# A change to a kernel

A Trainium2 kernel in Tile. Each change is traced through the code before it is run; then its result is given, and at the end why.

## The inputs

From the reference program:

~~~python
D_MODEL = 1024
BATCH = 1
SEQ = 512
DEPTH = 2
ROPE_BASE = 10000.0
NORM_EPS = 1e-6
MLA_HEADS = D_MODEL // 128
MLA_QK_NOPE = 128
MLA_QK_ROPE = 64
MLA_V_DIM = 128
MLA_Q_LORA = 3 * D_MODEL // 8
MLA_KV_LORA = D_MODEL // 8
ATTN_Q_BLOCK = 128
POOL_WINDOWS = (2, 4, 8, 16)
POOL_GROUPS = len(POOL_WINDOWS)
POOL_GROUP_DIM = D_MODEL // POOL_GROUPS
MIX_A = MLA_HEADS * MLA_V_DIM
MIX_B = POOL_GROUPS * POOL_GROUP_DIM
EVEN_MIX = MIX_A + MIX_B
EVEN_SPLITS = (MLA_Q_LORA, MLA_Q_LORA + MLA_KV_LORA, MLA_Q_LORA + MLA_KV_LORA + MLA_QK_ROPE,
               MLA_Q_LORA + MLA_KV_LORA + MLA_QK_ROPE + MIX_B)
EVEN_IN = EVEN_SPLITS[-1] + EVEN_MIX
RET_HEADS = D_MODEL // 256
RET_DK = 256
RET_DV = 512
RET_CHUNK = 128
RET_QK = RET_HEADS * RET_DK
RET_V = RET_HEADS * RET_DV
ODD_IN = 2 * RET_QK + 2 * RET_V
N_EVEN = (DEPTH + 1) // 2
N_ODD = DEPTH // 2
kernel_name = 'hybrid_mla_pool_retention_encoder'
_drawn_inputs = setup_inputs
def setup_inputs(seed: int = 0) -> dict:
    key = jax.random.key(seed)
    ks = jax.random.split(key, 24)
    f32 = jnp.float32
    nrm = lambda k, shape, scale: jax.random.normal(k, shape, f32) * scale
    gain = lambda k, shape: 1.0 + 0.05 * jax.random.normal(k, shape, f32)
    x = jax.random.normal(ks[0], (BATCH, SEQ, D_MODEL), f32)
    positions = (jnp.arange(SEQ, dtype=jnp.int32)[None, :]
                 + jax.random.randint(ks[1], (BATCH, 1), 0, 4096, dtype=jnp.int32))
    base_decay = jnp.log(2.0 ** (5.0 + jnp.arange(RET_HEADS, dtype=f32)) - 1.0)
    return {
        'x': x,
        'positions': positions,
        'a_norm_g': gain(ks[2], (N_EVEN, D_MODEL)),
        'a_w_in': nrm(ks[3], (N_EVEN, D_MODEL, EVEN_IN), D_MODEL ** -0.5),
        'a_q_norm_g': gain(ks[4], (N_EVEN, MLA_Q_LORA)),
        'a_w_uq': nrm(ks[5], (N_EVEN, MLA_Q_LORA, MLA_HEADS * (MLA_QK_NOPE + MLA_QK_ROPE)), MLA_Q_LORA ** -0.5),
        'a_kv_norm_g': gain(ks[6], (N_EVEN, MLA_KV_LORA)),
        'a_w_ukv': nrm(ks[7], (N_EVEN, MLA_KV_LORA, MLA_HEADS * (MLA_QK_NOPE + MLA_V_DIM)), MLA_KV_LORA ** -0.5),
        'a_pool_w': nrm(ks[8], (N_EVEN, POOL_GROUPS, POOL_GROUP_DIM, POOL_GROUP_DIM), POOL_GROUP_DIM ** -0.5),
        'a_pool_scale': 1.0 + 0.1 * jax.random.normal(ks[9], (N_EVEN, MIX_B), f32),
        'a_w_out': nrm(ks[10], (N_EVEN, EVEN_MIX, D_MODEL), EVEN_MIX ** -0.5),
        'r_norm_g': gain(ks[11], (N_ODD, D_MODEL)),
        'r_w_in': nrm(ks[12], (N_ODD, D_MODEL, ODD_IN), D_MODEL ** -0.5),
        'r_decay_fwd': base_decay[None, :] + 0.1 * jax.random.normal(ks[13], (N_ODD, RET_HEADS), f32),
        'r_decay_bwd': base_decay[None, :] + 0.1 * jax.random.normal(ks[14], (N_ODD, RET_HEADS), f32),
        'r_gn_g': gain(ks[15], (N_ODD, RET_V)),
        'r_w_out': nrm(ks[16], (N_ODD, RET_V, D_MODEL), RET_V ** -0.5),
        'final_norm_g': gain(ks[17], (D_MODEL,)),
    }
def setup_inputs(seed=0):
    import zlib
    import numpy as np
    out = dict(_drawn_inputs(seed))
    spreads = {}
    factors = {'a_q_norm_g': 8.0,
     'a_kv_norm_g': 8.0,
     'a_pool_scale': 5.135,
     'r_norm_g': 3.182,
     'r_gn_g': 6.355}
    for name, (base, spread) in spreads.items():
        noise = np.random.default_rng([zlib.crc32(name.encode()), seed]).standard_normal(out[name].shape)
        drawn = base * np.exp(spread * noise) if base else spread * noise
        out[name] = __import__('jax').numpy.asarray(drawn.astype(out[name].dtype))
    for name, factor in factors.items():
        out[name] = (out[name] * factor).astype(out[name].dtype)
    return out
~~~

## The kernel

This version passes the check below.

~~~python
import math
from contextlib import ExitStack
import numpy as np
import concourse.bass as bass
import concourse.tile as tile
from concourse import mybir
from concourse._compat import with_exitstack
from concourse.masks import make_identity
F32 = mybir.dt.float32
F32R = mybir.dt.float32r
I32 = mybir.dt.int32
I16 = mybir.dt.int16
AF = mybir.ActivationFunctionType
ALU = mybir.AluOpType
AX = mybir.AxisListType
P = 128
T = 512
DM = 1024
EPS = 1e-6
TWO_PI = 2.0 * math.pi
INV_2PI = 1.0 / TWO_PI
PIECES = (6.28125, 0.0019378662109375, -2.562999725341797e-06, 3.968374073792802e-09)
RND = 12582912.0
PI_LO = 3.1415925
WINDOWS = (2, 4, 8, 16)
PAD = 16
QN, KVN, PSC, RN, GN = 0, 3, 4, 12, 20
NVEC = 36
@with_exitstack
def trunk(ctx: ExitStack, tc: tile.TileContext, x, positions, a_norm_g, a_w_in, a_q_norm_g, a_w_uq,
          a_kv_norm_g, a_w_ukv, a_pool_w, a_pool_scale, a_w_out, r_norm_g, r_w_in, r_decay_fwd,
          r_decay_bwd, r_gn_g, r_w_out, final_norm_g, freqs, edges, out):
    nc = tc.nc
    sb = ctx.enter_context(tc.tile_pool(name="sb", bufs=1))
    ps = ctx.enter_context(tc.tile_pool(name="ps", bufs=1, space=bass.MemoryType.PSUM))
    count = [0]
    BUFS = {"hT": 16, "xT": 8, "y": 8, "V": 8, "qk": 8, "pt": 8, "t": 8, "l1": 13,
            "raw": 3, "wH": 3, "wL": 3, "sm": 24}
    PBUFS = {"mm": 4, "sc": 2, "tr": 2}
    def S(tag, shape=(P, T), dt=F32):
        count[0] += 1
        return sb.tile(list(shape), dt, tag=tag, name=f"{tag}_{count[0]}", bufs=BUFS[tag])
    def C(name, shape, dt=F32):
        return sb.tile(list(shape), dt, tag=name, name=name, bufs=1)
    def PS(tag):
        count[0] += 1
        return ps.tile([P, T], F32, tag=tag, name=f"{tag}_{count[0]}", bufs=PBUFS[tag])
    mm = nc.tensor.matmul
    act = nc.scalar.activation
    V = nc.vector
    G = nc.gpsimd
    pin = tc.keep_in_program_order
    def f(ap):
        return ap.bitcast(F32)
    def mm3(pt, lH, lL, rH, rL, st, sp, pin=False):
        i = mm(pt, lhsT=lH, rhs=rH, start=st, stop=False)
        if pin:
            tc.keep_in_program_order(i)
        mm(pt, lhsT=lH, rhs=rL, start=False, stop=False)
        mm(pt, lhsT=lL, rhs=rH, start=False, stop=sp)
    def split(src, tag):
        h = S(tag, dt=F32R)
        l = S(tag, dt=F32R)
        nc.scalar.copy(h, src)
        V.tensor_sub(l, src, f(h))
        return h, l
    def wunit(src, *dims):
        return wsplit(*wload(src, *dims))
    def wload(src, *dims):
        n = int(np.prod(dims))
        names = "abc"[:len(dims)]
        pat = f"p ({' '.join(names)}) -> p {' '.join(names)}"
        kw = dict(zip(names, dims))
        raw = S("raw", (P, 1024))
        rv = raw[:, :n].rearrange(pat, **kw) if len(dims) > 1 else raw[:, :n]
        if isinstance(src, list):
            for i, one in enumerate(src):
                nc.sync.dma_start(rv[:, :, i], one)
        else:
            nc.sync.dma_start(rv, src)
        return raw, n, pat, kw, len(dims)
    def wsplit(raw, n, pat, kw, nd, cuts=1, then=lambda i: i):
        h = S("wH", (P, 1024), F32R)
        l = S("wL", (P, 1024), F32R)
        for i in range(cuts):
            c = slice(i * n // cuts, (i + 1) * n // cuts)
            then(nc.scalar.copy(h[:, c], raw[:, c]))
            then(V.tensor_sub(l[:, c], raw[:, c], f(h[:, c])))
        if nd > 1:
            return h[:, :n].rearrange(pat, **kw), l[:, :n].rearrange(pat, **kw)
        return h[:, :n], l[:, :n]
    w_in = a_w_in[0]
    vrow0 = S("t")[:8, :P]
    nc.scalar.dma_start(vrow0, a_norm_g.rearrange("o (k p) -> (o k) p", p=P))
    xt = [[None] * 4 for _ in range(4)]
    def load_x(q):
        for i in range(2):
            v = S("l1").rearrange("p (t n) -> p t n", t=2)
            nc.sync.dma_start(v, x[0, i * 256:(i + 1) * 256, q * 256:(q + 1) * 256]
                              .rearrange("(t p) n -> p t n", p=P))
            xt[2 * i][q] = v[:, 0]
            xt[2 * i + 1][q] = v[:, 1]
    def w_cols(w, c0):
        return wunit(w[:, c0:c0 + P].rearrange("(k p) n -> p k n", p=P), 8, P)
    raws = []
    def load_pair(q):
        load_x(q)
        raws.append(wload(w_in[q * 256:(q + 1) * 256, 0:384].rearrange("(k p) n -> p k n", p=P), 2, 384))
    for q in range(3):
        load_pair(q)
    zero = S("t", dt=F32R)
    G.memset(f(zero), 0.0)
    warm = PS("sc")
    for i in range(6):
        mm(warm, lhsT=zero[:, 0:P], rhs=zero, start=True, stop=True)
    ident = C("ident", (P, P))
    make_identity(nc, ident)
    ones = C("ones", (P, P), F32R)
    G.memset(f(ones), 1.0)
    mhalf = C("mhalf", (P, 4))
    G.memset(mhalf, -0.5)
    vps = PS("tr")
    nc.tensor.transpose(vps[:, :8], vrow0, ident[:8, :8])
    cols0 = C("cols0", (P, 8))
    pin(V.tensor_copy(cols0, vps[:, :8]))
    cols = C("cols", (P, NVEC))
    def col(i):
        return cols[:, i:i + 1]
    def pow_mhalf(sums, scale):
        v = S("sm", (P, 4))
        V.tensor_scalar(out=v, in0=sums, scalar1=scale, scalar2=EPS, op0=ALU.mult, op1=ALU.add)
        r = S("sm", (P, 4))
        G.tensor_tensor(out=r, in0=v, in1=mhalf, op=ALU.pow)
        return r
    def token_sums(sq):
        h, l = split(sq, "t")
        pt = PS("tr")
        tc.keep_in_program_order(mm(pt, lhsT=ones, rhs=h, start=True, stop=False))
        mm(pt, lhsT=ones, rhs=l, start=False, stop=True)
        sums = S("sm", (P, 4))
        junk = S("t")
        for t in range(4):
            tk = slice(t * P, (t + 1) * P)
            V.scalar_tensor_tensor(out=junk[:, tk], in0=pt[:, tk], scalar=1.0, in1=ident, op0=ALU.mult,
                                   op1=ALU.mult, accum_out=sums[:, t:t + 1])
        return sums
    def bcast(r, scale=1.0):
        if scale != 1.0:
            rs = S("sm", (P, 4))
            V.tensor_scalar(out=rs, in0=r, scalar1=scale, scalar2=1.0, op0=ALU.mult, op1=ALU.mult)
            r = rs
        rh = S("sm", (P, 4), F32R)
        V.tensor_copy(rh, r)
        rl = S("sm", (P, 4))
        V.tensor_sub(rl, r, f(rh))
        dh = S("t", dt=F32R)
        dl = S("t", dt=F32R)
        for t in range(4):
            tk = slice(t * P, (t + 1) * P)
            V.tensor_scalar(out=dh[:, tk], in0=ident, scalar1=f(rh)[:, t:t + 1], scalar2=1.0,
                            op0=ALU.mult, op1=ALU.mult)
            act(dl[:, tk], ident, AF.Copy, scale=rl[:, t:t + 1])
        pt = PS("tr")
        tc.keep_in_program_order(mm(pt, lhsT=ones, rhs=dh, start=True, stop=False))
        mm(pt, lhsT=ones, rhs=dl, start=False, stop=True)
        return pt
    later = []
    def tick(n):
        for _ in range(min(n, len(later))):
            later.pop(0)()
    def tables(ci, sgn, tag, work):
        r, k, kh, c, s = S(work), S(work), S(work), S(tag), S(tag)
        def ts(out, a, s1, s2, o0, o1):
            later.append(lambda: V.tensor_scalar(out=out, in0=a, scalar1=s1, scalar2=s2, op0=o0, op1=o1))
        def stt(out, a, sc, b, o1=ALU.add):
            later.append(lambda: V.scalar_tensor_tensor(out=out, in0=a, scalar=sc, in1=b, op0=ALU.mult, op1=o1))
        later.append(lambda: pin(V.tensor_scalar(out=r, in0=posf, scalar1=fq[:, ci:ci + 1], scalar2=1.0,
                                                 op0=ALU.mult, op1=ALU.mult)))
        ts(k, r, INV_2PI, RND, ALU.mult, ALU.add)
        ts(k, k, RND, 1.0, ALU.subtract, ALU.mult)
        ts(kh, k, 1.0 / 4096.0, RND, ALU.mult, ALU.add)
        ts(kh, kh, RND, 4096.0, ALU.subtract, ALU.mult)
        stt(k, kh, -1.0, k)
        for part in (kh, k):
            for pc in PIECES[:3]:
                stt(r, part, -pc, r)
        stt(k, kh, 1.0, k)
        stt(r, k, -PIECES[3], r)
        ts(k, r, INV_2PI, RND, ALU.mult, ALU.add)
        ts(k, k, RND, 1.0, ALU.subtract, ALU.mult)
        for pc in PIECES:
            stt(r, k, -pc, r)
        ts(r, r, PI_LO, -PI_LO, ALU.min, ALU.max)
        later.append(lambda: act(s, r, AF.Sin, scale=sgn))
        stt(k, r, -1.0, r, ALU.min)
        later.append(lambda: act(c, k, AF.Sin, bias=fq[:, 3:4]))
        return c, s
    hH, hL, xT = [], [], []
    held = [PS("mm") for _ in range(3)]
    def x_pair(q):
        pts = []
        for k in (2 * q, 2 * q + 1):
            pt = PS(("tr", "tr", "sc", "sc")[k % 4])
            for t in range(4):
                nc.tensor.transpose(pt[:, t * P:(t + 1) * P], xt[t][q][:, (k % 2) * P:(k % 2 + 1) * P], ident)
            h = S("hT", dt=F32R)
            l = S("hT", dt=F32R)
            pin(act(h, pt, AF.Copy, scale=cols0[:, k:k + 1]))
            pin(V.scalar_tensor_tensor(out=l, in0=pt, scalar=cols0[:, k:k + 1], in1=f(h), op0=ALU.mult,
                                       op1=ALU.subtract))
            hH.append(h)
            hL.append(l)
            pts.append(pt)
        u = wsplit(*raws[q], cuts=2, then=pin)
        xT.extend([S("xT"), S("xT")])
        pin(nc.scalar.copy(xT[-2], pts[0]))
        pin(V.tensor_copy(xT[-1], pts[1]))
        return u
    us = [x_pair(0)]
    load_pair(3)
    fq = C("fq", (P, 4))
    nc.sync.dma_start(fq, freqs)
    posf = C("posf", (P, T))
    posi = S("V", dt=I32)
    nc.sync.dma_start(posi, positions[0].partition_broadcast(P))
    for q in range(4):
        if q < 3:
            us.append(x_pair(q + 1))
        uH, uL = us[q]
        for k in (2 * q, 2 * q + 1):
            for m in range(3):
                ms = slice(m * P, (m + 1) * P)
                mm3(held[m], uH[:, k % 2, ms], uL[:, k % 2, ms], hH[k], hL[k], k == 0, k == 7)
    pin(V.tensor_copy(posf, posi))
    vrow = S("t")[:NVEC, :P]
    for src, at, n in ((a_q_norm_g, QN, 3), (a_kv_norm_g, KVN, 1),
                       (a_pool_scale, PSC, 8), (r_norm_g, RN, 8), (r_gn_g, GN, 16)):
        nc.sync.dma_start(vrow[at:at + n, :], src.rearrange("o (k p) -> (o k) p", p=P))
    edge = C("edge", (P, 64))
    nc.sync.dma_start(edge, edges.partition_broadcast(P))
    dec = C("dec", (P, 8))
    nc.sync.dma_start(dec[:, 0:4], r_decay_fwd[0].partition_broadcast(P))
    nc.sync.dma_start(dec[:, 4:8], r_decay_bwd[0].partition_broadcast(P))
    vps = PS("tr")
    nc.tensor.transpose(vps[:, :NVEC], vrow, ident[:NVEC, :NVEC])
    V.tensor_copy(cols, vps[:, :NVEC])
    def gemm_T(w, c0, nm, evac, hH, hL):
        for m in range(nm):
            uH, uL = w_cols(w, c0 + m * P)
            pt = PS("mm")
            for k in range(8):
                mm3(pt, uH[:, k], uL[:, k], hH[k], hL[k], k == 0, k == 7)
            evac(m, pt)
            tick(2)
    cq = []
    def keep_R(m, pt):
        c = S("y")
        V.tensor_mul(c, pt, R)
        cq.append(c)
    ssq = C("ssq", (P, 16))
    for q in range(4):
        for t in range(4):
            junk = S("t")
            act(junk[:, 0:256], xt[t][q], AF.Square, accum_out=ssq[:, 4 * t + q:4 * t + q + 1])
    ss = S("sm", (P, 4))
    V.tensor_reduce(out=ss, in_=ssq.rearrange("p (t q) -> p t q", q=4), axis=AX.X, op=ALU.add)
    R = C("R", (P, T))
    rp = bcast(pow_mhalf(ss, 1.0 / DM))
    nc.scalar.copy(R, rp)
    for m in range(3):
        keep_R(m, held[m])
    gemm_T(w_in, 384, 1, keep_R, hH, hL)
    raw = S("raw", (P, 1024))
    r3 = raw[:, 0:512].rearrange("p (k n) -> p k n", k=8)
    nc.sync.dma_start(r3, w_in[:, 512:576].rearrange("(k p) n -> p k n", p=P))
    u = S("wH", (P, 1024), F32R)
    u3 = u.rearrange("p (k n) -> p k n", k=8)
    nc.scalar.copy(u3[:, :, 0:64], r3)
    V.tensor_sub(u3[:, :, 64:128], r3, f(u3[:, :, 0:64]))
    krp = PS("mm")
    for k in range(8):
        mm(krp, lhsT=u3[:, k], rhs=hH[k], start=k == 0, stop=False)
        mm(krp, lhsT=u3[:, k], rhs=hL[k], start=False, stop=k == 7)
    def rope_rows(pt, c, s):
        raw = S("t")
        sw = S("t")
        t1 = S("t")
        nc.scalar.copy(raw, pt)
        for b in range(4):
            o = b ^ 1
            nc.sync.dma_start(sw[b * 32:(b + 1) * 32], raw[o * 32:(o + 1) * 32])
        V.tensor_mul(t1, raw, c)
        V.tensor_mul(sw, sw, s)
        V.tensor_add(t1, t1, sw)
        return t1
    kr = S("y")
    low = S("t")
    nc.scalar.copy(low[0:64], krp[64:128])
    V.tensor_add(low[0:64], krp[0:64], low[0:64])
    V.tensor_mul(kr[0:64], low[0:64], R[0:64])
    nc.scalar.copy(kr[64:128], kr[0:64])
    def norm_T(cs, n, gcol, scale):
        sq = S("t")
        act(sq, cs[0], AF.Square)
        for c in cs[1:]:
            s2 = S("t")
            act(s2, c, AF.Square)
            V.tensor_add(sq, sq, s2)
        yield
        r = pow_mhalf(token_sums(sq), 1.0 / n)
        yield
        rb = bcast(r, scale)
        H, L = [], []
        for i, c in enumerate(cs):
            t = S("t")
            V.scalar_tensor_tensor(out=t, in0=c, scalar=col(gcol + i), in1=rb, op0=ALU.mult, op1=ALU.mult)
            h, l = split(t, "l1")
            H.append(h)
            L.append(l)
        yield H, L
    GATE = 1600
    gp = C("gp", (P, 2, T))
    def gate_in(mt):
        def ev(m, pt):
            V.tensor_mul(gp[:, mt % 2], pt, R)
        gemm_T(w_in, GATE + mt * P, 1, ev, hH, hL)
    def gate_pair():
        act(gp, gp, AF.Silu)
    POOL = 576
    W = T + 2 * PAD
    plu = {}
    def pool_in(gi):
        w = WINDOWS[gi]
        left = w // 2
        right = w - 1 - left
        dd = []
        def pool_ev(m, pt):
            u = S("pt", (P, W))
            G.memset(u[:, 0:PAD], 0.0)
            G.memset(u[:, PAD + T:], 0.0)
            V.tensor_mul(u[:, PAD:PAD + T], pt, R)
            cur, n, step = u, W, 1
            while step < w:
                nx = S("pt", (P, W))
                n -= step
                V.tensor_add(nx[:, 0:n], cur[:, 0:n], cur[:, step:step + n])
                cur = nx
                step *= 2
            at = PAD - left
            V.tensor_mul(cur[:, at:at + left], cur[:, at:at + left], edge[:, gi * 16:gi * 16 + left])
            if right:
                V.tensor_mul(cur[:, at + T - right:at + T], cur[:, at + T - right:at + T],
                             edge[:, gi * 16 + 8:gi * 16 + 8 + right])
            d = S("t")
            V.scalar_tensor_tensor(out=d, in0=cur[:, at:at + T], scalar=1.0 / w, in1=u[:, PAD:PAD + T],
                                   op0=ALU.mult, op1=ALU.subtract)
            dd.append(split(d, "qk"))
        gemm_T(w_in, POOL + gi * 256, 2, pool_ev, hH, hL)
        if gi % 2 == 0:
            plu[0] = wunit(a_pool_w[0, gi:gi + 2].rearrange("g (k p) n -> p (g k) n", p=P), 4, 256)
        return dd
    def pool_out(gi, dd, ytag, gated=False):
        plus = plu[0]
        res = []
        if not gated:
            gate_in(8 + gi * 2)
            gate_in(9 + gi * 2)
        gate_pair()
        for m in range(2):
            pt = PS("mm")
            for k in range(2):
                ms = slice(m * P, (m + 1) * P)
                mm3(pt, plus[0][:, (gi % 2) * 2 + k, ms], plus[1][:, (gi % 2) * 2 + k, ms],
                    dd[k][0], dd[k][1], k == 0, k == 1)
            y = S("t")
            V.scalar_tensor_tensor(out=y, in0=pt, scalar=col(PSC + gi * 2 + m), in1=gp[:, m],
                                   op0=ALU.mult, op1=ALU.mult)
            res.append(split(y, ytag))
        return res
    norms = [norm_T(cq[0:3], 384, QN, 192.0 ** -0.5), norm_T(cq[3:4], 128, KVN, 1.0)]
    for n in norms:
        next(n)
    dd = pool_in(0)
    for n in norms:
        next(n)
    gate_in(8)
    (qnH, qnL), (kvH, kvL) = [next(n) for n in norms]
    kvH, kvL = kvH[0], kvL[0]
    gate_in(9)
    ys = pool_out(0, dd, "y", True)
    uq = a_w_uq[0].rearrange("(k p) (h c) -> p k h c", p=P, c=192)
    ukv = a_w_ukv[0].rearrange("p (h c) -> p h c", c=256)
    wout = a_w_out[0]
    def w_out_quarter(kq, ys, evac):
        for mp in range(4):
            uH, uL = wunit(wout[kq * 512:(kq + 1) * 512, mp * 256:(mp + 1) * 256]
                           .rearrange("(k p) n -> p k n", p=P), 4, 256)
            for m2 in range(2):
                pt = PS("mm")
                for k in range(4):
                    mm3(pt, uH[:, k, m2 * P:(m2 + 1) * P], uL[:, k, m2 * P:(m2 + 1) * P],
                        ys[k][0], ys[k][1], k == 0, k == 3)
                evac(mp * 2 + m2, pt)
                tick(3)
    def add_xT(m, pt):
        V.tensor_add(xT[m], pt, xT[m])
    def values(g4):
        uH, uL = wunit(ukv[:, g4 * 4:(g4 + 1) * 4, 128:256], 4, P)
        uH = uH.rearrange("p a b -> p (a b)")
        uL = uL.rearrange("p a b -> p (a b)")
        vH, vL = [], []
        for t in range(4):
            pt = PS("mm")
            tk = slice(t * P, (t + 1) * P)
            mm3(pt, kvH[:, tk], kvL[:, tk], uH, uL, True, True)
            h, l = split(pt, "V")
            vH.append(h)
            vL.append(l)
        return vH, vL
    def q_rope(pair):
        uH, uL = wunit([uq[:, :, 2 * pair + i, 128:192] for i in range(2)], 3, 2, 64)
        pt = PS("mm")
        for k in range(3):
            mm3(pt, uH[:, k].rearrange("p a b -> p (a b)"), uL[:, k].rearrange("p a b -> p (a b)"),
                qnH[k], qnL[k], k == 0, k == 2)
        q = rope_rows(pt, CA, SA)
        s0 = S("l1", dt=F32R)
        s1 = S("l1", dt=F32R)
        nc.scalar.copy(s0[0:64], q[0:64])
        V.tensor_sub(s0[64:128], q[0:64], f(s0[0:64]))
        nc.scalar.copy(s1[64:128], q[64:128])
        V.tensor_sub(s1[0:64], q[64:128], f(s1[64:128]))
        return s0, s1
    knu = {}
    def qk_nope(h):
        uH, uL = wunit(uq[:, :, h, 0:128], 3, P)
        pt = PS("mm")
        for k in range(3):
            mm3(pt, uH[:, k], uL[:, k], qnH[k], qnL[k], k == 0, k == 2)
        q = split(pt, "qk")
        if h % 2 == 0:
            knu[0] = wunit(ukv[:, h:h + 2, 0:128], 2, P)
        uH, uL = knu[0]
        pt = PS("mm")
        mm3(pt, uH[:, h % 2], uL[:, h % 2], kvH, kvL, True, True)
        return q, split(pt, "qk")
    def scores(q, k, st):
        es = []
        for t in range(4):
            tk = slice(t * P, (t + 1) * P)
            pt = PS("sc")
            mm3(pt, q[0][:, tk], q[1][:, tk], k[0], k[1], True, False)
            mm(pt, lhsT=st[:, tk], rhs=KH, start=False, stop=False)
            mm(pt, lhsT=st[:, tk], rhs=KL, start=False, stop=True)
            mx = S("sm", (P, 4))
            V.tensor_reduce(out=mx[:, 0:1], in_=pt, axis=AX.X, op=ALU.max, negate=True)
            e = S("t")
            act(e, pt, AF.Exp, bias=mx[:, 0:1], accum_out=mx[:, 1:2])
            V.reciprocal(mx[:, 2:3], mx[:, 1:2])
            if t % 2:
                act(e, e, AF.Copy, scale=mx[:, 2:3])
            else:
                V.tensor_scalar_mul(e, e, mx[:, 2:3])
            es.append(e)
        return es
    def probs_T(es):
        pH, pL = [], []
        for j in range(4):
            pt = PS("tr")
            for t in range(4):
                nc.tensor.transpose(pt[:, t * P:(t + 1) * P], es[t][:, j * P:(j + 1) * P], ident)
            h, l = split(pt, "pt")
            pH.append(h)
            pL.append(l)
        return pH, pL
    def head_out(pp, vv, hc, g):
        pH, pL = pp
        pt = PS("mm")
        cs = slice(hc * P, (hc + 1) * P)
        for j in range(4):
            mm3(pt, vv[0][j][:, cs], vv[1][j][:, cs], pH[j], pL[j], j == 0, j == 3)
        y = S("t")
        V.tensor_mul(y, pt, g)
        return split(y, "y")
    CA, SA = tables(0, fq[:, 2:3], "l1", "V")
    ys += pool_out(1, pool_in(1), "y")
    w_out_quarter(2, ys, add_xT)
    tick(99)
    kq = rope_rows(kr, CA, SA)
    KH, KL = split(kq, "l1")
    vv = values(0)
    st = q_rope(0)
    qk = qk_nope(0)
    ys = []
    prev = None
    gate_in(0)
    for h in range(8):
        es = scores(qk[0], qk[1], st[h % 2])
        if prev is not None:
            ys.append(head_out(*prev))
        if h == 4:
            vv = values(1)
        if h < 7:
            qk = qk_nope(h + 1)
        if h < 7:
            gate_in(h + 1)
        if h % 2 == 0:
            gate_pair()
        if h == 4:
            w_out_quarter(0, ys, add_xT)
            ys = []
        if h % 2 == 0 and h < 6:
            nst = q_rope(h // 2 + 1)
        if h % 2 == 1:
            st = nst
        prev = (probs_T(es), vv, h % 4, gp[:, h % 2])
    dd2 = pool_in(2)
    ys.append(head_out(*prev))
    ys2 = pool_out(2, dd2, "V") + pool_out(3, pool_in(3), "V")
    cosr, sinr = tables(1, 1.0, "l1", "qk")
    w_out_quarter(1, ys, add_xT)
    tick(99)
    na = S("sm", (P, 8))
    V.scalar_tensor_tensor(out=na, in0=dec, scalar=-1.0, in1=dec, op0=ALU.mult, op1=ALU.min)
    ex = S("sm", (P, 8))
    act(ex, na, AF.Exp)
    den = S("sm", (P, 8))
    V.tensor_scalar(out=den, in0=ex, scalar1=2.0, scalar2=1.0, op0=ALU.add, op1=ALU.mult)
    V.reciprocal(den, den)
    z = S("sm", (P, 8))
    V.tensor_mul(z, ex, den)
    z2 = S("sm", (P, 8))
    V.tensor_mul(z2, z, z)
    acc8 = S("sm", (P, 8))
    V.tensor_scalar(out=acc8, in0=z2, scalar1=1.0 / 19, scalar2=1.0 / 17, op0=ALU.mult, op1=ALU.add)
    for n in range(15, 0, -2):
        V.tensor_mul(acc8, acc8, z2)
        V.tensor_scalar(out=acc8, in0=acc8, scalar1=1.0 / n, scalar2=1.0, op0=ALU.add, op1=ALU.mult)
    V.tensor_mul(acc8, acc8, z)
    lg = C("lg", (P, 8))
    V.tensor_scalar(out=lg, in0=dec, scalar1=0.0, scalar2=1.0, op0=ALU.min, op1=ALU.mult)
    V.scalar_tensor_tensor(out=lg, in0=acc8, scalar=-2.0, in1=lg, op0=ALU.mult, op1=ALU.add)
    nlb = C("nlb", (P, 8))
    V.tensor_scalar(out=nlb, in0=lg, scalar1=-1.0, scalar2=1.0, op0=ALU.mult, op1=ALU.mult)
    E = T + 3 * P
    idx = S("l1", (P, 1024), I16)[:, :E]
    idi = S("raw", (P, 1024), I32)[:, :E]
    G.iota(idi, pattern=[[1, E]], base=-3 * P, channel_multiplier=-1)
    G.tensor_copy(idx, idi)
    h2H, h2L = [None] * 8, [None] * 8
    sqs = S("l1")
    def close_layer(m, pt):
        V.tensor_add(xT[m], pt, xT[m])
        h = S("hT", dt=F32R)
        l = S("hT", dt=F32R)
        act(h, xT[m], AF.Copy, scale=col(RN + m))
        V.scalar_tensor_tensor(out=l, in0=xT[m], scalar=col(RN + m), in1=f(h), op0=ALU.mult, op1=ALU.subtract)
        h2H[m], h2L[m] = h, l
    w_out_quarter(3, ys2, close_layer)
    def decay(h):
        e = gp.rearrange("p a b -> p (a b)")[:, :E]
        V.tensor_scalar(out=e, in0=idx, scalar1=nlb[:, 4 + h:5 + h], scalar2=1.0, op0=ALU.mult, op1=ALU.mult)
        V.scalar_tensor_tensor(out=e, in0=idx, scalar=lg[:, h:h + 1], in1=e, op0=ALU.mult, op1=ALU.min)
        act(e, e, AF.Exp)
        return [e[:, (3 - j) * P:(3 - j) * P + T] for j in range(4)]
    wr = r_w_in[0]
    wo = r_w_out[0]
    acc = [[None] * 2 for _ in range(4)]
    def acc_in(hf):
        pts = [PS(tag) for tag in ("tr", "tr", "sc", "sc")]
        for t in range(4):
            for k in range(4):
                nc.tensor.transpose(pts[t][:, k * P:(k + 1) * P], xT[hf * 4 + k][:, t * P:(t + 1) * P], ident)
        return pts
    def acc_set(hf, pts):
        for t in range(4):
            a = S("xT")
            nc.scalar.copy(a, pts[t])
            acc[t][hf] = a
    def qk_gemm(c0, n=2):
        pts = []
        gemm_T(wr, c0, n, lambda m, pt: pts.append(pt), h2H, h2L)
        return pts
    def rope_pair(pts):
        a, b, c, d = S("t"), S("t"), S("t"), S("t")
        V.tensor_mul(a, pts[0], cosr)
        V.tensor_mul(c, pts[0], sinr)
        V.tensor_mul(b, pts[1], sinr)
        V.tensor_mul(d, pts[1], cosr)
        V.tensor_sub(a, a, b)
        V.tensor_add(c, c, d)
        return split(a, "qk"), split(c, "qk")
    def r_values(h):
        pts = [PS("mm") for _ in range(4)]
        for kp in range(4):
            uH, uL = wunit(wr[kp * 256:(kp + 1) * 256, 2048 + h * T:2048 + (h + 1) * T]
                           .rearrange("(k p) n -> p k n", p=P), 2, T)
            for k2 in range(2):
                k = kp * 2 + k2
                for t in range(4):
                    tk = slice(t * P, (t + 1) * P)
                    mm3(pts[t], h2H[k][:, tk], h2L[k][:, tk], uH[:, k2], uL[:, k2], k == 0, k == 7)
        vH, vL = [], []
        for t in range(4):
            v = S("t")
            sm = S("sm", (P, 4))
            act(v, pts[t], AF.Copy, scale=r2[:, t:t + 1], accum_out=sm[:, 0:1])
            V.tensor_scalar(out=sm[:, 1:2], in0=sm[:, 0:1], scalar1=-1.0 / T, scalar2=1.0, op0=ALU.mult, op1=ALU.mult)
            hh = S("V", dt=F32R)
            ll = S("V", dt=F32R)
            act(hh, v, AF.Identity, bias=sm[:, 1:2])
            V.scalar_tensor_tensor(out=ll, in0=v, scalar=sm[:, 1:2], in1=f(hh), op0=ALU.add, op1=ALU.subtract)
            vH.append(hh)
            vL.append(ll)
        return vH, vL
    def r_scores(q, k, ds):
        sH, sL = [], []
        for j in range(4):
            tk = slice(j * P, (j + 1) * P)
            pt = PS("sc")
            for i in range(2):
                mm3(pt, k[i][0][:, tk], k[i][1][:, tk], q[i][0], q[i][1], i == 0, i == 1)
            s = S("t")
            V.scalar_tensor_tensor(out=s, in0=pt, scalar=0.0625, in1=ds[j], op0=ALU.mult, op1=ALU.mult)
            a, b = split(s, "pt")
            sH.append(a)
            sL.append(b)
        return sH, sL
    def r_gates(h, m0=0, n=4):
        gs = []
        def ev(m, pt):
            t = S("t")
            V.tensor_mul(t, pt, R)
            g = S("l1")
            act(g, t, AF.Silu)
            gs.append(g)
        gemm_T(wr, 4096 + h * T + m0 * P, n, ev, h2H, h2L)
        return gs
    def r_head_out(h, vv, ss, gs, ytag):
        ys = []
        sq = None
        for m in range(4):
            ms = slice(m * P, (m + 1) * P)
            pt = PS("mm")
            for j in range(4):
                mm3(pt, vv[0][j][:, ms], vv[1][j][:, ms], ss[0][j], ss[1][j], j == 0, j == 3)
            t = S("t")
            act(t, pt, AF.Square)
            if sq is None:
                sq = t
            else:
                V.tensor_add(sq, sq, t)
            y = S("t")
            V.scalar_tensor_tensor(out=y, in0=pt, scalar=col(GN + h * 4 + m), in1=gs[m], op0=ALU.mult, op1=ALU.mult)
            ys.append(split(y, ytag))
        return ys, sq
    def r_out(h, ys, rs, last=False, mid=None):
        for hf in range(2):
            us = [wunit(wo[h * T + i * 256:h * T + (i + 1) * 256, hf * T:(hf + 1) * T]
                        .rearrange("(k p) n -> p k n", p=P), 2, T) for i in range(2)]
            for t in range(4):
                tk = slice(t * P, (t + 1) * P)
                n = 2 if last and hf == 1 and t == 3 else 1
                for c in range(n):
                    cs = slice(c * T // n, (c + 1) * T // n)
                    pt = PS("mm")
                    for k in range(4):
                        mm3(pt[:, :T // n], ys[k][0][:, tk], ys[k][1][:, tk], us[k // 2][0][:, k % 2, cs],
                            us[k // 2][1][:, k % 2, cs], k == 0, k == 3)
                    if mid and hf == 0 and t == 0:
                        mid()
                    a = acc[t][hf][:, cs]
                    V.scalar_tensor_tensor(out=a, in0=pt[:, :T // n], scalar=rs[:, t:t + 1], in1=a,
                                           op0=ALU.mult, op1=ALU.add)
                    if last:
                        finish(t, hf, c, n)
    fsum = C("fsum", (P, 12))
    gF = []
    scaled = {}
    mean = {}
    def finish(t, hf, c, n):
        cs = slice(c * T // n, (c + 1) * T // n)
        a = acc[t][hf][:, cs]
        junk = S("t")
        at = 8 + c if n > 1 else hf * 4 + t
        act(junk[:, cs], a, AF.Square, accum_out=fsum[:, at:at + 1])
        if c == 0:
            scaled[t, hf] = S("t")
        V.tensor_mul(scaled[t, hf][:, cs], a, gF[hf][:, cs])
        if hf == 0:
            mean[t] = S("sm", (P, 4))
            V.tensor_scalar(out=mean[t][:, 0:1], in0=fsum[:, at:at + 1], scalar1=1.0 / DM, scalar2=EPS,
                            op0=ALU.mult, op1=ALU.add)
            return
        V.scalar_tensor_tensor(out=mean[t][:, 0:1], in0=fsum[:, at:at + 1], scalar=1.0 / DM, in1=mean[t][:, 0:1],
                               op0=ALU.mult, op1=ALU.add)
        if c == n - 1:
            scale_out(t)
    def scale_out(t):
        s1 = mean[t]
        G.tensor_tensor(out=s1[:, 2:3], in0=s1[:, 0:1], in1=mhalf[:, 0:1], op=ALU.pow)
        for i in range(2):
            b = scaled[t, i]
            if t < 3:
                G.tensor_scalar(out=b, in0=b, scalar1=s1[:, 2:3], scalar2=1.0, op0=ALU.mult, op1=ALU.mult)
            elif i == 0:
                V.tensor_scalar_mul(b, b, s1[:, 2:3])
            else:
                act(b, b, AF.Copy, scale=s1[:, 2:3])
            nc.sync.dma_start(out[0, t * P:(t + 1) * P, i * T:(i + 1) * T], b)
    pend = None
    for h in range(4):
        if h == 0:
            pts = acc_in(0)
            pq = qk_gemm(0, 1)
            act(sqs, xT[0], AF.Square)
            for m in range(1, 8):
                t = S("t")
                act(t, xT[m], AF.Square)
                V.tensor_add(sqs, sqs, t)
            acc_set(0, pts)
            pq += qk_gemm(P, 1)
            r2 = pow_mhalf(token_sums(sqs), 1.0 / DM)
            pk = qk_gemm(1024, 1)
            rp = bcast(r2)
            nc.scalar.copy(R, rp)
            V.tensor_mul(cosr, cosr, R)
            V.tensor_mul(sinr, sinr, R)
        else:
            pq = qk_gemm(h * 256)
            pk = qk_gemm(1024 + h * 256, 1)
            pend.append(pow_mhalf(token_sums(psq), 1.0 / T))
        q = rope_pair(pq)
        k = rope_pair(pk + qk_gemm(1024 + h * 256 + P, 1))
        if h == 0:
            acc_set(1, acc_in(1))
        if pend is not None and h < 3:
            r_out(*pend)
        ds = decay(h)
        if h == 0:
            gs = r_gates(h, 0, 2)
        vv = r_values(h)
        ss = r_scores(q, k, ds)
        gs = gs + r_gates(h, 2, 2) if h == 0 else r_gates(h)
        ys, sq = r_head_out(h, vv, ss, gs, "y" if h < 3 else "hT")
        if h == 3:
            for i in range(2):
                gt = S("l1")
                nc.scalar.dma_start(gt, final_norm_g[i * T:(i + 1) * T].partition_broadcast(P))
                gF.append(gt)
            own = []
            r_out(*pend, mid=lambda: own.append(pow_mhalf(token_sums(sq), 1.0 / T)))
            r_out(h, ys, own[0], last=True)
        pend, psq = [h, ys], sq
_INS = ['x', 'positions', 'a_norm_g', 'a_w_in', 'a_q_norm_g', 'a_w_uq', 'a_kv_norm_g', 'a_w_ukv',
        'a_pool_w', 'a_pool_scale', 'a_w_out', 'r_norm_g', 'r_w_in', 'r_decay_fwd', 'r_decay_bwd',
        'r_gn_g', 'r_w_out', 'final_norm_g']
def _constants():
    def inv(dim):
        e = (np.arange(0, dim, 2, dtype=np.float32) / np.float32(dim)).astype(np.float64)
        return (np.float32(1.0) / np.power(10000.0, e).astype(np.float32)).astype(np.float32)
    p = np.arange(P)
    freqs = np.stack([inv(64)[p % 32], inv(256)[p], np.where(p % 64 < 32, -1.0, 1.0),
                      np.full(P, math.pi / 2)], axis=1).astype(np.float32)
    edges = np.ones((4, 2, 8), np.float32)
    for g, w in enumerate(WINDOWS):
        left = w // 2
        right = w - 1 - left
        for i in range(left):
            edges[g, 0, i] = w / (i + right + 1)
        for i in range(right):
            edges[g, 1, i] = w / (left + right - i)
    return freqs, edges.reshape(64)
def kernel(**inputs):
    import concourse.bacc as _bacc
    from concourse.bass_utils import run_bass_kernel_spmd as _run
    nc = _bacc.Bacc("TRN2", target_bir_lowering=False, num_devices=1)
    arrays, args = {}, []
    given = {n: np.ascontiguousarray(inputs[n]) for n in _INS}
    given['freqs'], given['edges'] = _constants()
    for name, a in given.items():
        arrays[f"in_{name}_dram"] = a
        args.append(nc.dram_tensor(f"in_{name}_dram", a.shape, mybir.dt.from_np(a.dtype), kind="ExternalInput").ap())
    args.append(nc.dram_tensor("out_0_dram", (1, T, DM), F32, kind="ExternalOutput").ap())
    with tile.TileContext(nc) as tc:
        trunk(tc, *args)
    r = _run(nc, [arrays], core_ids=[0])
    return r.results[0]["out_0_dram"]
~~~

## The check

Each version is built for the chip and then run in the instruction-level simulator with its race detector on. The run must end, and the outputs must be finite and agree with the reference within bounds. A version can fail by a data race, a semaphore race, a deadlock, NaN or inf, wrong values, a read of memory that it has not written, or a refusal by the build. The simulator fills memory that was never written with NaN and refuses most reads of bytes that still belong to an earlier tile. Tile gives a tile its slot at its first write; tiles of one tag take their slots in the order in which the code first writes them, while other ready work may be reordered; a deadlock over slots is found when the kernel is built.

## Change 1, to the kernel above

~~~diff
--- before.py
+++ after.py
@@ -34,8 +34,8 @@
     sb = ctx.enter_context(tc.tile_pool(name="sb", bufs=1))
     ps = ctx.enter_context(tc.tile_pool(name="ps", bufs=1, space=bass.MemoryType.PSUM))
     count = [0]
-    BUFS = {"hT": 16, "xT": 8, "y": 8, "V": 8, "qk": 8, "pt": 8, "t": 8, "l1": 13,
-            "raw": 3, "wH": 3, "wL": 3, "sm": 24}
+    BUFS = {"hT": 16, "xT": 8, "y": 8, "V": 8, "qk": 8, "pt": 8, "t": 10, "l1": 12,
+            "raw": 4, "wH": 3, "wL": 3, "sm": 24}
     PBUFS = {"mm": 4, "sc": 2, "tr": 2}
     def S(tag, shape=(P, T), dt=F32):
         count[0] += 1
~~~

### Trace

1. The diff has one hunk, the `BUFS` table.
   - `"t"`: 8 to 10 slots of 2048 bytes per partition.
   - `"l1"`: 13 to 12 slots of 2048 bytes.
   - `"raw"`: 3 to 4 slots of 4096 bytes.
   - PSUM tags, shapes, indices and instructions stay as they were.

2. Does SBUF still hold everything? Growth is 4096 - 2048 + 4096 = 6144 bytes.
   - hT is 32768; xT, y, V and qk are 4 * 16384 = 65536; pt is 8 * 544 * 4 = 17408. Subtotal 115712.
   - t is 20480, l1 24576, raw 16384, and wH and wL 24576 together. Subtotal 201728.
   - sm is 24 * 32 = 768, giving 202496.
   - Single tiles rounded up to 32 bytes: ident 512, ones 512, mhalf 32, cols0 32, cols 160, fq 32, posf 2048, edge 256, dec 32, ssq 64, R 2048, gp 4096, lg 32, nlb 32, fsum 64. Sum 9952.
   - The total is 212448. The Trainium skill's SBUF page gives 224 KiB less 16 KiB of descriptor scratch, about 208 KiB usable. The sum fits with only a few hundred bytes over, a thin margin but on the right side.

3. Do the extra `t` and `raw` slots create a hazard? Both tags only gain slots. `raw` has a DMA writer or iota and readers in the split or copy; a fourth slot lets one more load run ahead. Neither tag loses a tile that it could hold before.

4. The first use of `l1` is `load_x`: two tiles for each of four q, 8 in all. Their last readers are the transposes and `act(junk[:, 0:256], xt[t][q], AF.Square, ...)`. The next `l1` tiles are from `split(t, "l1")` in `norm_T`: 6 for q and 2 for kv. Four slots are free at once, and the squares release the other eight without needing any norm output. This phase closes at 12.

5. Which `l1` tiles are live at the start of attention?
   - `qnH`, `qnL`: 6, read by `qk_nope(h)` up to h = 7.
   - `kvH`, `kvL`: 2, read by `values(1)` and by `qk_nope(7)`.
   - `CA`, `SA`: 2, from `tables(0, fq[:, 2:3], "l1", "V")`, read by `q = rope_rows(pt, CA, SA)` up to `q_rope(3)`, called at h = 4.
   - `KH, KL = split(kq, "l1")`: 2, read by every `scores`.
   
   The sum is 12, which equals the new slot count.

6. The next `l1` first write is `nc.scalar.copy(s0[0:64], q[0:64])` in `q_rope(0)`. It wants a thirteenth slot. Do 13 slots suffice in the passing code although s0 and s1 would make 14? `scores` at h = 0 reads only `st[0]`. The write of s1 can be delayed until those scores release s0, then s1 takes that slot, and later pairs follow one at a time. So the passing code needs 12 + 1 = 13, and the old constant agrees.

7. With 12 slots, can one of the twelve be released before s0 is written?
   - `KH`, `KL`: their readers are the scores, and head 0's `mm(pt, lhsT=st[:, tk], rhs=KH, ...)` itself reads s0. No release.
   - `CA`, `SA`: the last reader is `q_rope(3)`, whose `raw`, `sw` and `t1` are `t` tiles. Tiles of a tag are first written in code order, and the four `e = S("t")` of head 0 come earlier. Those `e` tiles need scores that need s0. Ten `t` slots change nothing, because the order bars `q_rope(3)`, not the slot count.
   - `qnH`, `qnL`, `kvH`, `kvL`: `qk_nope(7)` must write `qk` tiles. Each head takes four of 8 `qk` slots, so heads 0 and 1 fill them, and head 2 must wait for head 0's scores, which wait for s0.
   
   Every release lies behind head 0's scores, so the cycle is closed: s0 waits for a slot, each slot waits for readers behind the scores, and the scores wait for s0. No reordering of ready work breaks it.

8. Later `l1` use, for completeness: the retention phase holds `cosr`, `sinr`, `idx`, `sqs` at first, then gates four at a time with `sqs` finished. For h = 0 that is 3 lasting tiles plus 4 gates, and the last head adds two `gF` tiles. Twelve slots cover this.

9. Weighing: the space total fits narrowly and the enlarged tags are harmless. The shortage at s0 is certain on every schedule: 12 lasting tiles occupy all 12 slots. The forecast is a slot deadlock found while the kernel is built, before any simulated value.

Verdict before the run: it deadlocks (chance of passing: 3 in 100).

### Result

The version deadlocked.

~~~text
DeadlockException: Deadlock detected!
Tile l1_266_1163 (needed by I-1165, InstTensorCopy from kernel.py::429) is waiting for a slot of tag 'l1' of pool 'sb' (bufs=12); all of that tag's slots are held by l1_150_634, l1_151_635, l1_153_640, l1_154_641, l1_156_646, l1_157_647, l1_164_669, l1_165_670, l1_181_735, l1_182_736, l1_242_1093, l1_243_1094.
Tile sc_290_1259 (needed by I-1260, InstMatmult from kernel.py::56) is waiting for a slot of tag 'sc' of pool 'ps' (bufs=2); all of that tag's slots are held by sc_284_1235, sc_287_1247.
Tile wH_391_1652 (needed by I-1654, InstTensorCopy from kernel.py::87) is waiting for a slot of tag 'wH' of pool 'sb' (bufs=3); all of that tag's slots are held by wH_347_1483, wH_353_1503, wH_359_1517.
Tile raw_446_1868 (needed by I-1869, InstDMACopy from kernel.py::80) is waiting for a slot of tag 'raw' of pool 'sb' (bufs=4); all of that tag's slots are held by raw_390_1650, raw_399_1678, raw_403_1711, raw_440_1848.
If the tiles on a line above must be live at the same time, raise bufs= for their tag or give some of them another tag.
  line 785, in kernel: with tile.TileContext(nc) as tc:
~~~

## Trying a fix

Steps 5 to 7 found it: l1_266_1163, awaited by I-1165, is s0 in `q_rope(0)`, and the 12 holders are the lasting tiles. The repair needs room outside `l1`; restoring 13 beside the other two increases overruns step 2's space, so s0 and s1 move to `t`.

~~~diff
--- before.py
+++ after.py
@@ -425,6 +425,6 @@
                 qnH[k], qnL[k], k == 0, k == 2)
         q = rope_rows(pt, CA, SA)
-        s0 = S("l1", dt=F32R)
-        s1 = S("l1", dt=F32R)
+        s0 = S("t", dt=F32R)
+        s1 = S("t", dt=F32R)
         nc.scalar.copy(s0[0:64], q[0:64])
         V.tensor_sub(s0[64:128], q[0:64], f(s0[0:64]))
~~~

`l1` then holds exactly its 12 lasting tiles through attention, and SBUF stays at 212448 bytes. The risk moves to `t`: at head 0, s0, s1, four `e`, three rope tiles and the next s0 fill 10 slots, but finished scores and `probs_T` release some before the next s1. At head 1, three rope inputs and four `e` leave room for `y`. No cycle appears; a miscount in the thin space margin remains possible. Chance of passing: 88 in 100.

The patched version passed the check.

The run confirms that the build completes and the check passes with 12 `l1`, 10 `t` and 4 `raw` slots; it was not run on a chip. The patch cures the fault and keeps every line of the change. During attention it gives up the room gained in `t`: the `s0` and `s1` pairs now sit there, and at head 1 up to three of those tiles can be live, against two added slots. The code shows no other place that needs the same mend.

## Why change 1 failed

The deciding rule is the slot rule stated with the check: a tile takes its slot at its first write, and tiles of one tag are first written in code order. A first write that finds the tag full needs some holder's last access, read or write, to finish without it. In the original kernel `"l1": 13` gave `s0` a place beside the twelve lasting tiles, and `s1` could follow in the slot that `s0` left.

On a chip. The build stops while the instructions are being ordered, so no program exists and nothing reaches a chip.

The trace in hindsight. Steps 5 to 7 decided it, and the message confirms the list of holders. Recounted, step 2's growth is 6144 bytes and its total 212448, which leaves only a few hundred bytes of the about 208 KiB; the patched version, with the same slot table, was built and passed. Step 6's claim that 13 suffice, with `s1` written late, is borne out by the original kernel. The failing build stopped before step 8's retention phase could be tried; the patched version, which runs that phase with 12 `l1` slots, bears the count out. The trace named no second fault, and none appeared.

To carry over. When a change takes a slot from a tag, list the tiles of that tag that stay live across the loop and add the one that the first trip must write. If the slots only equal the lasting tiles, check whether any last reader can run before that write, given the first-write order and slot counts of the other tags.
